# A change to a kernel

A Trainium2 kernel in raw Bass for eight cores. Each change is traced through the code before it is run; then its result is given, and at the end why.

## The inputs

From the reference program:

~~~python
D_MODEL = 1024
BATCH = 1
SEQ = 512
DEPTH = 2
CHUNK = 128
D_SGU = D_MODEL
SGU_GROUPS = 8
SGU_GC = D_SGU // SGU_GROUPS
D_POOL = D_MODEL
POOL_WINDOWS = (2, 4, 8, 16)
POOL_GROUPS = len(POOL_WINDOWS)
POOL_GC = D_POOL // POOL_GROUPS
D_CONV = D_MODEL
CONV_WIDTH = 31
N_BRANCH = 3
D_FF = -(-8 * D_MODEL // (3 * 256)) * 256
EPS = 1e-6
OFF_U = 0
OFF_V = OFF_U + D_SGU
OFF_POOL = OFF_V + D_SGU
OFF_GLU = OFF_POOL + D_POOL
OFF_GATE = OFF_GLU + 2 * D_CONV
D_IN = OFF_GATE + N_BRANCH * D_MODEL
kernel_name = "hybrid_sgu_pool_conv_adaln_block"
_drawn_inputs = setup_inputs
def setup_inputs(seed: int = 0) -> dict:
    key = jax.random.key(seed)
    ks = jax.random.split(key, 32)
    L, D = DEPTH, D_MODEL
    def nrm(k, shape, scale):
        return jax.random.normal(k, shape, dtype=jnp.float32) * scale
    return {
        "x": nrm(ks[0], (BATCH, SEQ, D), 1.0),
        "c": nrm(ks[1], (BATCH, D), 1.0),
        "w_ada": nrm(ks[2], (L, D, 6 * D), 0.5 * D ** -0.5),
        "b_ada": nrm(ks[3], (L, 6 * D), 0.01),
        "g_mix": 1.0 + nrm(ks[4], (L, D), 0.1),
        "w_in": nrm(ks[5], (L, D, D_IN), D ** -0.5),
        "b_in": nrm(ks[6], (L, D_IN), 0.01),
        "sgu_ln_g": 1.0 + nrm(ks[7], (L, D_SGU), 0.1),
        "sgu_ln_b": nrm(ks[8], (L, D_SGU), 0.01),
        "sgu_w_s": nrm(ks[9], (L, SGU_GROUPS, CHUNK, CHUNK), 0.5 * CHUNK ** -0.5),
        "sgu_b_s": 1.0 + nrm(ks[10], (L, SGU_GROUPS, CHUNK), 0.1),
        "w_pa": nrm(ks[11], (L, D_SGU, D), D_SGU ** -0.5),
        "pool_w": nrm(ks[12], (L, POOL_GROUPS, POOL_GC, POOL_GC), POOL_GC ** -0.5),
        "pool_scale": 1.0 + nrm(ks[13], (L, D_POOL), 0.1),
        "w_pb": nrm(ks[14], (L, D_POOL, D), D_POOL ** -0.5),
        "conv_w": nrm(ks[15], (L, CONV_WIDTH, D_CONV), CONV_WIDTH ** -0.5),
        "conv_b": nrm(ks[16], (L, D_CONV), 0.01),
        "conv_ln_g": 1.0 + nrm(ks[17], (L, D_CONV), 0.1),
        "conv_ln_b": nrm(ks[18], (L, D_CONV), 0.01),
        "w_pc": nrm(ks[19], (L, D_CONV, D), D_CONV ** -0.5),
        "w_out": nrm(ks[20], (L, D, D), D ** -0.5),
        "g_ffn": 1.0 + nrm(ks[21], (L, D), 0.1),
        "w_ffn_in": nrm(ks[22], (L, D, 2 * D_FF), D ** -0.5),
        "w_ffn_out": nrm(ks[23], (L, D_FF, D), D_FF ** -0.5),
        "g_final": 1.0 + nrm(ks[24], (D,), 0.1),
    }
def setup_inputs(seed=0):
    import zlib
    import numpy as np
    out = dict(_drawn_inputs(seed))
    spreads = {}
    factors = {'b_ada': 3.554,
     'b_in': 8.0,
     'sgu_ln_g': 8.0,
     'sgu_ln_b': 64.0,
     'sgu_b_s': 3.361,
     'conv_b': 8.0,
     'conv_ln_g': 3.247,
     'conv_ln_b': 42.214,
     'pool_scale': 3.109}
    for name, (base, spread) in spreads.items():
        noise = np.random.default_rng([zlib.crc32(name.encode()), seed]).standard_normal(out[name].shape)
        drawn = base * np.exp(spread * noise) if base else spread * noise
        out[name] = __import__('jax').numpy.asarray(drawn.astype(out[name].dtype))
    for name, factor in factors.items():
        out[name] = (out[name] * factor).astype(out[name].dtype)
    return out
~~~

## The kernel

This version passes the check below. Parts that the changes do not touch are left out, as marked.

~~~python
import concourse.bass as bass
from concourse import mybir
import numpy as np
from contextlib import ExitStack
CORES = 8
P = 128
D = 1024
S = 512
DEPTH = 2
CT = D // P
D_FF = 2816
FT = D_FF // P
CHUNK = 128
OWN = S // CORES
TAPS = 31
PAD = TAPS - 1
ZW = PAD + P
WINDOWS = (2, 4, 8, 16)
EPS = 1e-6
# ... lines 20 to 26 stand in the diff
SPLIT_ROWS = 6
W, E = "W", "E"
TILES = ((W, E), (W,))
IN_BLOCK = {"U": 0, "V": 2, "P": 4, "A": 6, "G": 8, "T0": 10, "T1": 12, "T2": 14}
IN_ROWS = 16
GT_ROW = {2: 16, 5: 18}
ROWS = 32
BLOCKS = (["G0", "A0", "G1", "A1", "V0", "V1", "P0", "P1", "U0", "U1", "T00", "T01", "T10", "PA0", "PA1", "POOL", "T11", "T20",
           "PB0", "PB1", "T21", "PC0", "PC1", "OUT0", "OUT1"]
          + [f"{k}{i}" for i in range(SILU_PAIRS) for k in ("FG", "FU")] + ["FGU", "FO"])
UNITS_OF = {b: 2 for b in BLOCKS} | {"POOL": 1, "FO": FT // 2}
# ... lines 38 to 61 stand in the diff
        for b in BLOCKS:
            out += [("a", *u) for u in ADA_BEFORE.get((l, b), [])]
            out += [("w", l, b, q) for q in range(UNITS_OF[b])]
    return out
STREAM = stream()
WEIGHT_UNITS = [u for u in STREAM if u[0] == "w"]
FIRST, LAST = {}, {}
for _k, (_, _l, _b, _q) in enumerate(WEIGHT_UNITS):
    FIRST.setdefault((_l, _b), 2 * _k)
# ... lines 71 to 76 stand in the diff
        if _b == "PB0":
            RESULTS += [("mean", _l), ("var", _l)]
        RESULTS += [("ada", *u) for u in ADA_AFTER[_l, _b]]
STAGES = {b: n for n, names in enumerate((("G0", "A0", "G1"), ("A1", "V0", "V1", "P0", "P1"),
                                          ("U0", "U1", "T00", "T01", "T10", "PA0", "PA1", "POOL", "T11", "PB0", "PB1"),
                                          ("T20", "T21", "PC0", "PC1", "OUT0", "OUT1"), ("FO",))) for b in names}
FFN_STAGE = 5
WHOLE_H = ("U0", "U1", "T00", "T01", "T10", "T11")
AHEAD = ((3, 6, 6, 6, 2, 6), (6, 6, 6, 6, 4, 6))
AHEAD_LAST = {"PC1": 5, "OUT1": 4}
def stage(b):
    return STAGES.get(b, FFN_STAGE)
def ahead(l, b):
    return min(AHEAD[l][stage(b)], AHEAD_LAST.get(b, LEAD))
def paired(l, b):
    return l == DEPTH - 1 and b not in BOTH_TILES
# ... lines 93 to 96 left out
PLACE = {s: n for n, s in enumerate(SPLIT)}
INSTANCES = []
for _l in range(DEPTH):
    for _b in BLOCKS:
        if _b in BOTH_TILES:
            INSTANCES += [(_l, _b, t) for t in TILES[_l]]
        elif _b in ("POOL", "FO"):
# ... lines 104 to 118 left out
for _l in range(DEPTH):
# ... lines 120 to 131 left out
FIX, COL = {}, {}
_n = 0
for _name, _k in (("c", CT), ("eps", 1), ("valid", 2), ("sel", 40), ("ident", P), ("ones", P), ("mean", P),
                  ("band", 4 * 2 * P), ("mask", 2 * P)):
# ... lines 136 to 140 left out
for _name, _k in (("g_mix", CT), ("g_ffn", CT), ("b_sh_m", CT), ("b_sc_m", CT), ("b_sh_f", CT), ("b_sc_f", CT),
                  ("conv_b", CT), ("conv_g", CT), ("conv_lb", CT), ("pool_scale", CT), ("b_s", 8), ("conv_w", CT * TAPS)):
# ... lines 143 to 148 left out
for _l, _from in ((0, FIRST[0, "A1"]), (1, FIRST[1, "V0"] + 1)):
# ... lines 150 to 152 left out
        for _k in range(_n):
# ... lines 154 to 158 left out
    def at(self, *event):
        return self.h, self.value[event]
    def up(self, *event):
        self.seen += self.unit
        assert self.value[event] == self.seen, (event, self.seen)
        return self.h, self.unit
def trunk(nc, x_in, fixed, cols, brows, ln_rows, final_row, ws, weights, out):
# ... lines 166 to 168 left out
    def place(name, width, dt=f32, offset=None):
        if offset is None:
            offset = top[0]
            top[0] += -(-4 * width // 32) * 32
        return nc.alloc_sbuf_tensor_at(name, [P, width], dt, offset=offset)
# ... lines 174 to 180 left out
    h = {W: place("h", 2 * D, f32r)}
    h_whole = place("h_whole", D, offset=x_e_at)
    r1 = top[0]
    r2, r3, r4 = r1 + 8 * D, r1 + 16 * D, r1 + 24 * D
    h[E] = place("h_e", D, f32r)
    half = place("half", 2 * NB)
    v = {W: place("v_w", D), E: place("v_e", D)}
    p = {W: place("p_w", D), E: place("p_e", D)}
    z = {W: place("z_w", D), E: place("z_e", D)}
    xn_e = place("xn_e", D, offset=r2)
    um, cv = place("um", 2 * D, f32r, r1), place("cv", 2 * D, f32r, r2)
    po, pool_op = place("po", 2 * D, f32r, r3), place("pool_op", 2 * D, f32r, r4)
    mg = place("mg", 2 * D, f32r, r1)
    ff = place("ff", 2 * FT * P, f32r, r1)
    all_of = {kind: place(f"{kind}_all", width, offset=at) for kind, width, at in (
        ("h2", D // 2, h_at), ("um", D // 2, r1), ("cv", D // 2, r2), ("po", D // 2, r3), ("pool", D // 2, r4), ("m", D // 2, r1),
        ("act", FT * OWN, r2))}
    zc = place("zc", CT * ZW)
    acc_at = top[0]
    acc = place("conv", D)
    brow_raw = place("brow_raw", DEPTH * NB, offset=acc_at)
    u = place("u", D)
    gates_at = top[0]
    gates = place("gates", 3 * D)
    ln_gb = place("ln_gb", 2 * D, offset=gates_at)
    g_final = place("g_final", D, offset=gates_at)
    tmp_at = top[0]
# ... lines 208 to 215 stand in the diff
    sel = place("sel", 40, f32r)
    cact = place("cact", CT)
    ada = place("ada", 6 * CT)
    gain = place("gain", 2 * CT)
    bn = place("bn", 2 * 12)
    mv, ms, warm = place("mv", 4), place("ms", 2), place("warm", 1)
    rstd, vstd = place("rstd", 2), place("vstd", 2)
    cstd = place("cstd", P)
    psum = nc.alloc_psum_tensor("psum", [P, 8 * NB], f32)
    def bank(b):
        return psum[:, NB * b:NB * (b + 1)]
    def acc_bank(l, b, t):
        return bank(NUMBER[l, b, t] % BANKS)
    def turn_bank(l, kind, t, h):
        return bank(BANKS + TURN[l, kind, t, h] % 2)
    ADA_BANK, RESULT_BANK = 6, 7
    def blk(t, k, w=NB):
        return t[:, k * w:(k + 1) * w]
    def c1(t, k):
        return t[:, k:k + 1]
    def three(t, a):
        return t.rearrange("p (a t) -> p a t", a=a)
    def hi_slot(s):
        return blk(whi, PLACE[s] % RING, SLOT)
    ident = fix[:, FIX["ident"]:FIX["ident"] + P]
    eps = c1(fix, FIX["eps"])
    mean = fix[:, FIX["mean"]:FIX["mean"] + P]
# ... lines 243 to 246 left out
    def span(l):
        return (0, P) if l == 0 else (P - OWN, OWN)
# ... lines 249 to 264 left out
        at = lo * op.shape[1] // 2 + k * P
        return three(op[:, at:at + n * P], n)
    def operand_of(l, kind):
        return all_of[kind] if whole(l, kind) else OPERAND[kind](l, W)
    def tokens(l, kind, t, src, k, n=4):
        return three(src[:, k * P:(k + n) * P], n)[:, :, P - OWN if compact(l, kind, t) else 0:P]
    def own(l, t, k, n=4):
        o, w = span(l)
        return three(t[:, k * P:(k + n) * P], n)[:, :, o:o + w]
    def modulated_to(l, kind, t):
        return h_whole if (kind, t) == ("h", W) else tmp_b
    def turn_width(kind, h):
        return NB // 2 if kind == "act" and h == SILU_PAIRS else NB
    ctx = ExitStack()
    with ctx:
        def sem(name):
            return ctx.enter_context(nc.semaphore(name))
        def signal(name, events, unit=1):
            return Signal(sem(name), events, unit)
        layers = range(DEPTH)
        first_in, fix_in, cols_in, brow_in, xw_in, xe_in = (sem(n) for n in ("first_in", "fix_in", "cols_in", "brow_in", "xw_in", "xe_in"))
        ws_in, ln_in, final_in, out_done = (sem(n) for n in ("ws_in", "ln_in", "final_in", "out_done"))
        raw_in = [sem(f"raw_in{k}") for k in range(RAW)]
        ws_masked = signal("ws_masked", [(l,) for l in layers])
        consts_ready = sem("consts_ready")
        hi_done = signal("hi_done", [(s,) for s in SPLIT])
        act_read = signal("act_read", [k for k in INSTANCES if (on_act(k[1]) or k[1] == "FGU")
                                       and not (stacked(*k) and k[1][0] == "P")])
        half_moved = signal("half_moved", STACKED)
# ... lines 294 to 300 stand in the diff
        vstd_ready = signal("vstd_ready", [(l, t) for l in layers for t in TILES[l]])
        cstd_ready = signal("cstd_ready", [(l,) for l in layers])
        c_is_hi = signal("c_is_hi", [(0, h) for h in range(2)])
        lo_done = signal("lo_done", [(s,) for s in SPLIT])
        dve_read = signal("dve_read", [k for k in INSTANCES if (not on_act(k[1]) or stacked(*k)) and k != LAST_FO])
        half_used = signal("half_used", [k for k in STACKED if kept(k[1])])
        scaled = signal("scaled", MOD_TURNS)
        z_ready = signal("z_ready", [(0, j, E) for j in range(2)])
        blank = sem("blank")
        brow_ready = sem("brow_ready")
        xn_ready = signal("xn_ready", [(*k, j) for k in NORMS[:-1] for j in range(2)])
        ms_ready = signal("ms_ready", NORMS)
        v_var = signal("v_var", [(l, t) for l in layers for t in TILES[l]])
        v_ready = signal("v_ready", [(l, t) for l in layers for t in TILES[l]])
        op_lo = signal("op_lo", [t for t in SPLIT_TURNS if not whole(*t[:2])])
        um_ready = signal("um_ready", [(l, h) for l in layers for h in range(2)])
        zpad_ready = signal("zpad_ready", [(1,)])
        conv_ready = signal("conv_ready", [(l,) for l in layers])
        centered = signal("centered", [(l,) for l in layers])
# ... lines 320 to 334 stand in the diff
        def raw_arrived(n):
            return raw_in[n % RAW], 16 * (n // RAW + 1)
        UNIT_AT = {}
        wn = 0
        for n, unit in enumerate(STREAM):
            if unit[0] == "w":
                UNIT_AT[2 * wn] = UNIT_AT[2 * wn + 1] = n
                wn += 1
        def raw_slot(s, t=raw):
            return t[:, UNIT_AT[s] % RAW * UNIT + s % 2 * SLOT:UNIT_AT[s] % RAW * UNIT + (s % 2 + 1) * SLOT]
# ... lines 345 to 348 left out
        def _(sp):
# ... lines 350 to 352 left out
            for n, unit in enumerate(STREAM):
                if n == 2:
                    sp.dma_start(x[W][:, :], x_in[0, :, :]).then_inc(xw_in, 16)
                    sp.dma_start(x[E][:, :], x_in[1, :, :]).then_inc(xe_in, 16)
                    sp.dma_start(col[:, :], cols[:, :]).then_inc(cols_in, 16)
                    sp.dma_start(brow_raw[0:2 * ROWS, :], brows[:, :]).then_inc(brow_in, 16)
                if unit == ("w", 0, "A0", 0):
                    sp.dma_start(fix[:, N_FIRST:N_FIX], fixed[:, N_FIRST:N_FIX]).then_inc(fix_in, 16)
                    sp.dma_start(ln_gb[:, :], ln_rows[0:1, :].to_broadcast([P, 2 * D])).then_inc(ln_in, 16)
                    sp.dma_start(wsT[:, :], ws[0, :, :]).then_inc(ws_in, 16)
                if unit == ("w", 0, "FG4", 0):
                    sp.wait_ge(*turn_done.at(0, "m", W, 1))
                    sp.dma_start(ln_gb[:, :], ln_rows[1:2, :].to_broadcast([P, 2 * D])).then_inc(ln_in, 16)
                    sp.dma_start(wsT[:, 0:8 * P], ws[1, :, 0:8 * P]).then_inc(ws_in, 16)
                if unit == ("w", 1, "FG4", 0):
                    sp.wait_ge(*turn_done.at(1, "m", W, 1))
                    sp.dma_start(g_final[:, :], final_row[0:1, :].to_broadcast([P, D])).then_inc(final_in, 16)
                if n >= RAW:
                    if STREAM[n - RAW][0] == "w":
                        sp.wait_ge(*slot_done.at(last_slot_of[n - RAW]))
                    else:
                        sp.wait_ge(*ada_used.at(*STREAM[n - RAW][1:]))
# ... lines 375 to 377 left out
                sp.dma_start(blk(raw, n % RAW, UNIT), weights[n, :, :]).then_inc(raw_in[n % RAW], 16)
# ... lines 379 to 383 left out
        def _(act):
            A = nc.scalar.activation
            state = {"hi": 0}
            def high_parts(upto):
                for s in range(state["hi"], min(upto, SLOTS)):
                    if direct(s):
                        continue
                    act.wait_ge(*raw_arrived(UNIT_AT[s]))
                    if PLACE[s] >= RING:
                        act.wait_ge(*slot_done.at(SPLIT[PLACE[s] - RING]))
                    nc.scalar.copy(hi_slot(s), raw_slot(s)).then_inc(*hi_done.up(s))
                state["hi"] = max(state["hi"], min(upto, SLOTS))
            def move_half(l, b, t):
                k = STACKED.index((l, b, t))
                if k >= 2:
                    prev = STACKED[k - 2]
                    act.wait_ge(*(half_used if kept(prev[1]) else dve_read).at(*prev))
                nc.scalar.copy(blk(half, k % 2)[P - OWN:P, :], acc_bank(l, b, t)[0:OWN, :]).then_inc(*half_moved.up(l, b, t))
# ... lines 402 to 411 stand in the diff
                        ada_rows(al, vec)
                high_parts(LAST[l, b] + ahead(l, b) + 1)
            def block_is_done(l, b):
                ahead_of(l, b)
                act.wait_ge(*slot_done.at(LAST[l, b]))
            def function(l, b, t, to, func):
# ... lines 418 to 424 left out
            def root(l, kind, t):
                n = 1 if t == E else 0
                act.wait_ge(*ms_ready.at(l, kind, t))
                A(c1(rstd, n), c1(ms, n), ACT.Sqrt, bias=eps).then_inc(*std_ready.up(l, kind, t))
            def modulated_hi(l, kind, t, h_):
                act.wait_ge(*scaled.at(l, kind, t, h_))
                nc.scalar.copy(operand(l, kind, t, HI, 4 * h_), tokens(l, kind, t, modulated_to(l, kind, t), 4 * h_)).then_inc(*op_hi.up(l, kind, t, h_))
            def plain_hi(l, kind, h_):
                n = turn_width(kind, h_) // P
                act.wait_ge(*turn_done.at(l, kind, W, h_))
                nc.scalar.copy(operand(l, kind, W, HI, 4 * h_, n),
                               tokens(l, kind, W, turn_bank(l, kind, W, h_), 0, n)).then_inc(*op_hi.up(l, kind, W, h_))
            def gate_rows(l, b):
                for al, vec, j in ADA_AFTER[l, b]:
                    if vec in GT_ROW:
                        act.wait_ge(*ada_summed.at(al, vec, j))
                        nc.scalar.copy(blk(gt[vec], j), bank(RESULT_BANK)).then_inc(*gt_ready.up(al, vec, j))
            act.wait_ge(first_in, 16)
            A(cact[:, :], fix[:, FIX["c"]:FIX["c"] + CT], ACT.Silu).then_inc(consts_ready, 1)
            nc.scalar.copy(sel[:, :], fix[:, FIX["sel"]:FIX["sel"] + 40]).then_inc(consts_ready, 1)
# ... lines 445 to 448 left out
            for l in range(DEPTH):
                nc.scalar.copy(brow[l][0:2 * ROWS, :], brow_raw[0:2 * ROWS, l * NB:(l + 1) * NB]).then_inc(consts_ready, 1)
            ada_rows(*ADA_FIRST[1])
            for l in range(DEPTH):
# ... lines 453 to 459 left out
                def z_columns(j):
                    for t in TILES[l]:
# ... lines 462 to 464 left out
                        nc.scalar.copy(to, of).then_inc(*z_moved.up(l, "z", t, j))
# ... lines 466 to 489 left out
                for j in range(2):
                    block_is_done(l, f"P{j}")
                    nc.scalar.copy(blk(p[W], j), acc_bank(l, f"P{j}", W)).then_inc(*act_read.up(l, f"P{j}", W))
# ... lines 493 to 517 left out
                passed_on("PA0")
                passed_on("PA1")
                block_is_done(l, "POOL")
                for j in range(2):
                    if stacked(l, "POOL", j):
                        move_half(l, "POOL", j)
                    else:
                        nc.scalar.copy(blk(tmp_a, j), acc_bank(l, "POOL", j)).then_inc(*act_read.up(l, "POOL", j))
                gate_rows(l, "POOL")
                for j in range(2):
                    act.wait_ge(*turn_done.at(l, "po", W, j))
                    for c in range(4):
                        i = A(operand(l, "po", W, HI, 4 * j + c, 1), tokens(l, "po", W, turn_bank(l, "po", W, j), c, 1), ACT.Copy,
                              scale=column(l, "pool_scale", 4 * j + c))
                    i.then_inc(*op_hi.up(l, "po", W, j))
                gate(1, 1)
                gate(2, 0)
                act.wait_ge(*centered.at(l))
                A(own(l, tmp_b, 0, CT), own(l, acc, 0, CT), ACT.Square).then_inc(*sq_ready.up(l))
                o, n = span(l)
                act.wait_ge(*var_done.at(l))
                A(cstd[:, 0:n], bank(RESULT_BANK)[:, 0:n], ACT.Sqrt, bias=eps).then_inc(*cstd_ready.up(l))
                passed_on("PB0")
                act.wait_ge(*c_norm.at(l))
                for k in range(CT):
                    to = operand(l, "cv", W, HI, k, 1) if whole(l, "cv") else own(l, tmp_b, k, 1)
                    A(to, own(l, acc, k, 1), ACT.Silu,
                      bias=column(l, "conv_lb", k), scale=column(l, "conv_g", k)).then_inc(*silu_ready.up(l, k))
                for j in range(0 if whole(l, "cv") else 2):
                    act.wait_ge(*silu_ready.at(l, 4 * j + 3))
                    nc.scalar.copy(operand(l, "cv", W, HI, 4 * j), own(l, tmp_b, 4 * j)).then_inc(*c_is_hi.up(l, j))
                passed_on("PB1")
                gate(2, 1)
                passed_on("PC0")
                if not stacked(l, "PC1", W):
                    passed_on("PC1")
                    plain_hi(l, "m", 0)
                else:
                    high_parts(LAST[l, "PC1"] + LEAD + 1)
                    plain_hi(l, "m", 0)
                    passed_on("PC1")
                high_parts(LAST[l, "PC1"] + RING + 1)
                plain_hi(l, "m", 1)
                A(warm[:, :], eps, ACT.Sqrt)
                passed_on("OUT0")
                passed_on("OUT1")
# ... lines 564 to 595 left out
        def _(dve):
# ... lines 597 to 602 left out
            def feed(upto):
                while state["unit"] < len(STREAM) and state["slot"] < upto:
                    n = state["unit"]
                    if STREAM[n][0] == "a":
                        state["unit"] += 1
                        continue
                    s = state["slot"]
                    if not direct(s):
                        dve.wait_ge(*hi_done.at(s))
                        V.tensor_tensor(lo_slot(s), raw_slot(s), hi_slot(s).bitcast(f32),
                                        ALU.subtract).then_inc(*lo_done.up(s))
                    conv(s)
                    state["slot"] += 1
                    if state["slot"] % 2 == 0:
                        state["unit"] += 1
            def feed_block(l, b):
                feed(LAST[l, b] + ahead(l, b))
            def ada_columns(al, vec):
                a = ada[:, vec * CT:(vec + 1) * CT]
# ... lines 622 to 629 stand in the diff
                    at = al * N_COL + COL[name]
                    then(V.tensor_scalar(g, a, 1.0, None, ALU.add))
                    then(V.tensor_tensor(g, g, col[:, at:at + CT], ALU.mult))
            def after(l, b):
                for al, vec, _ in ADA_AFTER[l, b]:
                    if vec not in GT_ROW:
                        ada_columns(al, vec)
            def sum_half(l, b, t, to, signal_it=True):
                k = STACKED.index((l, b, t))
                dve.wait_ge(*half_moved.at(l, b, t))
                V.tensor_tensor(to, acc_bank(l, b, t)[P - OWN:P, :], blk(half, k % 2)[P - OWN:P, :],
                                ALU.add).then_inc(*dve_read.up(l, b, t))
            def kept_sum(l, b, t):
                to = blk(half, STACKED.index((l, b, t)) % 2)[P - OWN:P, :]
# ... lines 644 to 654 left out
            def normalize(l, kind, t, to):
                n = 1 if t == E else 0
                then(V.bn_aggr(mv[:, 2 * n:2 * n + 2], bn[:, 12 * n:12 * n + 12]))
                V.scalar_tensor_tensor(out=c1(ms, n), in0=c1(mv, 2 * n), scalar=c1(mv, 2 * n), in1=c1(mv, 2 * n + 1),
                                       op0=ALU.mult, op1=ALU.add).then_inc(*ms_ready.up(l, kind, t))
                dve.wait_ge(*std_ready.at(l, kind, t))
                then(V.reciprocal(c1(rstd, n), c1(rstd, n)))
                for j in range(2 if to is not None else 0):
                    V.tensor_scalar(blk(to, j), blk(x[t], j), c1(rstd, n), None, ALU.mult).then_inc(*xn_ready.up(l, kind, t, j))
# ... lines 664 to 694 left out
            def conv(s):
# ... lines 696 to 715 left out
                if past == 2 * TAPS:
                    dve.wait_ge(conv_step, state["conv"])
                    V.memset(c1(bn, 0), 0.0).then_inc(*conv_ready.up(l))
            def mask_mixing(l):
# ... lines 720 to 722 left out
                for k in range(len(TILES[l])):
                    w3 = three(blk(wsT, k, 8 * P), 8)
                    mask = fix[:, FIX["mask"] + k * P:FIX["mask"] + (k + 1) * P]
                    i = V.tensor_tensor(w3, w3, three(mask, 1).to_broadcast([P, 8, P]), ALU.mult)
                i.then_inc(*ws_masked.up(l))
            def residual(l, b, j, vec):
                t, r = (j, rows(l)) if b == "FO" else (W, rows(l))
                dve.wait_ge(*gt_ready.at(l, vec, j))
                to = blk(tmp_b, j)[r, :]
                if (l, b, t) == LAST_FO:
                    dve.wait_ge(*half_moved.at(l, b, t))
                    moved = blk(half, STACKED.index((l, b, t)) % 2)[r, :]
# ... lines 735 to 740 left out
                else:
                    V.tensor_tensor(to, acc_bank(l, b, t)[r, :], blk(gt[vec], j)[r, :], ALU.mult).then_inc(*dve_read.up(l, b, t))
                    dve.wait_ge(*dve_read.at(l, b, t))
                then(V.tensor_tensor(blk(x[W], j)[r, :], blk(x[W], j)[r, :], to, ALU.add))
                then(statistics(W, 0, j))
            for l in range(DEPTH):
                V.memset(brow[l][2 * ROWS:P, :].bitcast(f32), 0.0).then_inc(brow_ready, 1)
# ... lines 748 to 754 stand in the diff
                    i = statistics(t, 1 if t == E else 0, j)
                then(i)
                normalize(0, "n1", t, xn_e if t == E else tmp_a)
            dve.wait_ge(consts_ready, 2 + DEPTH)
            for l in range(DEPTH):
                lo = brow[l][ROWS:2 * ROWS, :]
                V.tensor_tensor(lo, brow_raw[ROWS:2 * ROWS, l * NB:(l + 1) * NB], lo.bitcast(f32),
                                ALU.subtract).then_inc(brow_ready, 1)
            dve.wait_ge(cols_in, 16)
            for al, vec in ADA_FIRST:
                ada_columns(al, vec)
            for l in range(DEPTH):
# ... lines 767 to 771 left out
                feed(FIRST[l, "G0"] + ahead(l, "G0"))
                if l:
                    V.memset(three(zc[:, :], CT)[:, :, 0:PAD], 0.0).then_inc(*zpad_ready.up(1))
                for j in range(2):
                    feed_block(l, f"G{j}")
                    for k, t in enumerate(TILES[l]):
# ... lines 778 to 780 left out
                    for k, t in enumerate(TILES[l]):
# ... lines 782 to 810 left out
                for j in range(2):
# ... lines 812 to 817 left out
                    for k, t in list(enumerate(TILES[l]))[j:j + 1]:
# ... lines 819 to 824 left out
                        V.tensor_tensor(vt, vt, ln_gb[rt, D:2 * D], ALU.add).then_inc(*v_ready.up(l, t))
# ... lines 826 to 848 left out
                def branch(br, j):
# ... lines 850 to 860 left out
                    if br:
                        i = V.tensor_tensor(blk(gates, j)[r, :], blk(gates, j)[r, :], g, ALU.add)
# ... lines 863 to 867 left out
                feed_block(l, "POOL")
                for j in range(2):
                    function_input(l, "POOL", j, blk(tmp_a, j))
                after(l, "POOL")
                feed_block(l, "T11")
                for j in range(0 if whole(l, "po") else 2):
                    dve.wait_ge(*op_hi.at(l, "po", W, j))
                    for c in range(4):
                        ct = 4 * j + c
                        i = V.scalar_tensor_tensor(out=operand(l, "po", W, LO, ct, 1),
                                                   in0=tokens(l, "po", W, turn_bank(l, "po", W, j), c, 1),
                                                   scalar=column(l, "pool_scale", ct),
                                                   in1=operand(l, "po", W, HI, ct, 1).bitcast(f32), op0=ALU.mult, op1=ALU.subtract)
                    i.then_inc(*op_lo.up(l, "po", W, j))
                function_input(l, "T11", W, blk(gates, 3))
                after(l, "T11")
# ... lines 884 to 889 stand in the diff
                V.tensor_tensor(a3, a3, three(bank(RESULT_BANK)[:, 0:n], 1).to_broadcast([P, CT, n]),
                                ALU.subtract).then_inc(*centered.up(l))
                feed_block(l, "PB0")
                dve.wait_ge(*cstd_ready.at(l))
                then(V.reciprocal(cstd[:, 0:n], cstd[:, 0:n]))
                V.tensor_tensor(a3, a3, three(cstd[:, 0:n], 1).to_broadcast([P, CT, n]), ALU.mult).then_inc(*c_norm.up(l))
                branch(1, 0)
                after(l, "PB0")
                feed_block(l, "PB1")
# ... lines 899 to 903 left out
                after(l, "PB1")
                feed_block(l, "T21")
                function_input(l, "T21", W, blk(gates, 5))
                after(l, "T21")
                branch(2, 0)
                after(l, "PC0")
                feed_block(l, "PC1")
                if stacked(l, "PC1", W):
# ... lines 912 to 958 left out
        def _(pe):
# ... lines 960 to 1006 left out
            def gemm(l, b, operands, ready, bias=None, between={}, apart=False):
                if b not in ADA_IN_GAP:
                    ada_units(l, b)
                for t in operands:
                    free_bank(l, b, t)
                    if bias is not None:
                        k = bias + 20 * stacked(l, b, t)
                        pe.matmul(acc_bank(l, b, t), c1(sel, k).to_broadcast([P, P]), brow[l][:, :], start=True, stop=False)
                def slot(q, t, op):
                    for k in range(2):
                        kt = 2 * q + k
                        first, last = (q == 0, q == 3) if paired(l, b) else (kt == 0, kt == CT - 1)
                        i = products(l, b, t, acc_bank(l, b, t), op, kt, FIRST[l, b] + q, k, NB, first and bias is None, last)
                    return i
                order = [[(q, t) for t in operands] for q in range(4)]
                if apart:
                    order = [[(q, W)] for q in range(4)] + [[(q, E)] for q in range(4)]
                for group in order:
                    for q, t in group:
                        if q % 2 == 0 and ready:
                            pe.wait_ge(*ready[t][q // 2])
                        if t == W:
                            slot_ready(FIRST[l, b] + q)
                        i = slot(q, t, operands[t])
                    if t == list(operands)[-1]:
                        i.then_inc(*slot_done.up(FIRST[l, b] + q))
                    if q in between:
                        between[q]()
                for al, vec, j in ADA_AFTER[l, b]:
                    ada_sum(al, vec, j)
            def ada_unit(l, vec, q):
                k = VECTORS.index((l, vec))
                if q == 0 and k:
                    pe.wait_ge(*ada_kept.at(*VECTORS[k - 1]))
# ... lines 1041 to 1050 stand in the diff
                    ada_unit(al, vec, q)
            def free_result(*use):
                n = RESULTS.index(use)
                if n:
                    prev = RESULTS[n - 1]
                    if prev[0] == "mean":
                        pe.wait_ge(*centered.at(prev[1]))
                    elif prev[0] == "var":
                        pe.wait_ge(*cstd_ready.at(prev[1]))
                    elif prev[2] in GT_ROW:
                        pe.wait_ge(*gt_ready.at(*prev[1:]))
# ... lines 1062 to 1077 stand in the diff
                    return (scaled if kind == "h2" else op_hi).at(l, kind, t, j)
                return op_lo.at(l, kind, t, j)
            def halves(l, kind, t=W):
                return [operand_ready(l, kind, t, j) for j in range(2)]
            def w_in(l, b, tiles, **more):
                gemm(l, b, {t: h_whole if paired(l, b) else h[t] for t in tiles}, {t: halves(l, "h", t) for t in tiles}, IN_BLOCK[b[:-1]] + int(b[-1]), **more)
            def channel_mean(src, n, o):
                for ct in range(CT):
                    i = pe.matmul(bank(RESULT_BANK)[:, 0:n], mean, src[:, ct * P + o:ct * P + o + n], start=ct == 0, stop=ct == CT - 1)
# ... lines 1087 to 1093 stand in the diff
                for t in TILES[l]:
                    if l == 0:
                        al, vec = ADA_FIRST[0 if t == W else 1]
                        for q in range(VEC_UNITS):
                            ada_unit(al, vec, q)
                        if t == E:
                            for al, vec in ADA_FIRST:
                                ada_sum(al, vec)
# ... lines 1102 to 1104 left out
                if l == 0:
                    pe.wait_ge(brow_ready, 2 * DEPTH)
                    pe.wait_ge(blank, 3)
                w_in(l, "G0", TILES[l], apart=l == 0)
                w_in(l, "A0", TILES[l])
# ... lines 1110 to 1113 left out
                w_in(l, "G1", TILES[l], between={1: lambda: z_turns(0)})
                w_in(l, "A1", TILES[l])
                w_in(l, "V0", TILES[l])
                z_turns(1)
                w_in(l, "V1", TILES[l])
                w_in(l, "P0", TILES[l])
# ... lines 1120 to 1140 left out
                for j in range(2):
                    start_turn(l, "pool", W, j)
                    for c in range(4):
                        ct = 4 * j + c
                        for k, t in enumerate(TILES[l]):
# ... lines 1146 to 1149 left out
                for j in range(2):
                    gemm(l, f"PA{j}", {W: operand_of(l, "um")}, {W: halves(l, "um")})
                for al, vec, q in ADA_BEFORE.get((l, "POOL"), []):
                    ada_unit(al, vec, q)
                for j in range(2):
                    s = FIRST[l, "POOL"] + j
                    free_bank(l, "POOL", j)
                    slot_ready(s)
                    pe.wait_ge(*operand_ready(l, "pool", W, j))
                    for g in range(2):
                        for k in range(2):
                            i = products(l, "POOL", j, blk(acc_bank(l, "POOL", j), g, 2 * P), operand_of(l, "pool"), 4 * j + 2 * g + k,
                                         s, 2 * g + k, 2 * P, k == 0 or paired(l, "POOL"), k == 1 or paired(l, "POOL"))
                    i.then_inc(*slot_done.up(s))
                for al, vec, j in ADA_AFTER[l, "POOL"]:
                    ada_sum(al, vec, j)
                def po_turns():
# ... lines 1167 to 1184 stand in the diff
                    transposes(l, "m", W, j, blk(gates, j))
                for j in range(2):
                    gemm(l, f"PC{j}", {W: operand_of(l, "cv")}, {W: [silu_ready.at(l, 4 * k + 3) if whole(l, "cv") else c_is_lo.at(l, k) for k in range(2)]}, between={2: lambda: m_turn(0)} if j else {})
                for j in range(2):
                    gemm(l, f"OUT{j}", {W: operand_of(l, "m")}, {W: halves(l, "m")}, between={} if j else {1: lambda: m_turn(1)})
                ada_units(l, "FG0")
                for j in range(2):
# ... lines 1192 to 1197 left out
                for i in range(SILU_PAIRS):
                    gemm(l, f"FG{i}", {W: operand_of(l, "h2")}, {W: halves(l, "h2")})
                    if i:
                        act_turn(i - 1)
                    gemm(l, f"FU{i}", {W: operand_of(l, "h2")}, None)
                gemm(l, "FGU", {W: operand_of(l, "h2")}, None)
# ... lines 1204 to 1206 left out
                def ff_rows(kt, j):
                    s = FIRST[l, "FO"] + kt
                    return products(l, "FO", j, acc_bank(l, "FO", j), operand_of(l, "act"), kt, s, j, NB,
                                    kt == 0, kt == FT - 1)
                for kt in range(FT if l == DEPTH - 1 else FT - SPLIT_ROWS):
                    if kt == 4:
                        act_turn(SILU_PAIRS)
                    if kt % 4 == 0:
                        pe.wait_ge(*operand_ready(l, "act", W, kt // 4))
# ... lines 1216 to 1218 left out
                    i.then_inc(*slot_done.up(FIRST[l, "FO"] + kt))
                if l == DEPTH - 1:
                    break
                for kt in range(FT - SPLIT_ROWS, FT):
                    if kt % 4 == 0:
                        pe.wait_ge(*operand_ready(l, "act", W, kt // 4))
# ... lines 1225 to 1227 left out
                for kt in range(FT - SPLIT_ROWS, FT):
                    ff_rows(kt, 1).then_inc(*slot_done.up(FIRST[l, "FO"] + kt))
# ... lines 1230 to 1249 left out
def kernel(x, c, w_ada, b_ada, g_mix, w_in, b_in, sgu_ln_g, sgu_ln_b, sgu_w_s, sgu_b_s, w_pa, pool_w, pool_scale,
# ... lines 1251 to 1284 left out
        for vec, row in GT_ROW.items():
# ... lines 1286 to 1288 left out
    sel = np.zeros((P, 40), f)
    for k in range(20):
        sel[k, k] = sel[ROWS + k, k] = 1.0
        sel[k, 20 + k] = sel[ROWS + k, 20 + k] = 0.5
    arrays = []
    for core in range(CORES):
# ... lines 1295 to 1299 left out
        for tile, s0 in ((0, e0 + P), (1, e0)):
            for a in range(0, P, OWN):
                for b in range(0, P, OWN):
                    s, t = s0 + a, e0 + P + b
                    if s >= 0 and s // CHUNK == t // CHUNK:
                        part = sgu_w_s[:, :, t % CHUNK:t % CHUNK + OWN, s % CHUNK:s % CHUNK + OWN]
                        ws[:, a:a + OWN, tile, :, b:b + OWN] = part.transpose(0, 3, 1, 2)
        first = (e0 + P) % CHUNK
        col = np.concatenate([np.concatenate([
# ... lines 1309 to 1319 left out
    args = [nc.dram_tensor(k, a.shape, _mybir.dt.float32, kind="ExternalInput").ap() for k, a in arrays[0].items()]
    args.append(nc.dram_tensor("y_out", (OWN, D), _mybir.dt.float32, kind="ExternalOutput").ap())
# ... lines 1322 to 1324 left out
~~~

## The check

Each version is built for the chip and then run in the instruction-level simulator with its race detector on. The run must end, and the outputs must be finite and agree with the reference within bounds. A version can fail by a data race, a semaphore race, a deadlock, NaN or inf, wrong values, a read of memory that it has not written, or a refusal by the build. The simulator fills memory that was never written with NaN and refuses most reads of bytes that still belong to an earlier tile.

## Change 1, to the kernel above

~~~diff
--- before.py
+++ after.py
@@ -20,7 +20,7 @@
 NB = 512
 UNIT = 2048
 SLOT = UNIT // 2
-RAW = 9
+RAW = 10
 RING = 7
 LEAD = RING - 1
 SILU_PAIRS = 5
@@ -38,24 +38,26 @@
 BOTH_TILES = ("V0", "V1", "P0", "P1", "G0", "A0", "G1", "A1")
 SH_M, SC_M, GT_M, SH_F, SC_F, GT_F = range(6)
 VEC_UNITS = 4
+QUARTER = D // 4
+KEPT = 3
 ADA_BEFORE = {(0, "G0"): [(0, SH_M, q) for q in range(4)] + [(0, SC_M, q) for q in range(4)]}
 for _l, _vector, _blocks in (
         (0, (0, GT_M), ("A0", "A0", "G1", "G1")), (0, (0, SH_F), ("A1", "A1", "V0", "V1")),
         (0, (0, SC_F), ("P0", "P0", "P1", "U0")), (0, (1, SH_M), ("U1", "T00", "T01", "T10")),
-        (0, (1, SC_M), ("PA0", "PA1", "POOL", "T11")), (0, (0, GT_F), ("FG0",) * 4), (1, (1, GT_M), ("G0",) * 4),
-        (1, (1, SH_F), ("A1", "V1", "P1", "U1")), (1, (1, SC_F), ("T01", "PA0", "POOL", "T20")), (1, (1, GT_F), ("FG0",) * 4)):
+        (0, (1, SC_M), ("PA0", "PA1", "POOL", "T11")), (0, (1, SC_F), ("T20", "PB0", "PB1", "T21")),
+        (0, (1, GT_F), ("PC0", "PC1", "OUT0", "OUT1")), (0, (0, GT_F), ("FG0",) * 4), (1, (1, GT_M), ("G0",) * 4),
+        (1, (1, SH_F), ("A1", "V1", "P1", "U1"))):
     for _q, _b in enumerate(_blocks):
         ADA_BEFORE.setdefault((_l, _b), []).append((*_vector, _q))
 ADA_FIRST = [(0, SH_M), (0, SC_M)]
 ADA_IN_GAP = ("G0", "FG0")
 ADA_AFTER = {(_l, _b): [] for _l in range(DEPTH) for _b in BLOCKS}
-for _l in range(DEPTH):
-    for _k, _b in enumerate(BLOCKS):
-        for _al, _v, _q in ADA_BEFORE.get((_l, _b), []):
-            if _q == VEC_UNITS - 1 and (_l, _b) != (0, "G0"):
-                ADA_AFTER[_l, BLOCKS[_k + 1]].append((_al, _v, 0))
-                if _v in GT_ROW:
-                    ADA_AFTER[_l, BLOCKS[_k + 2]].append((_al, _v, 1))
+for _l, _vector, _blocks in (
+        (0, (0, GT_M), ("A1", "V0")), (0, (0, SH_F), ("P0",)), (0, (0, SC_F), ("U1",)), (0, (1, SH_M), ("PA0",)),
+        (0, (1, SC_M), ("T20",)), (0, (0, GT_F), ("FU0", "FG1")), (0, (1, SC_F), ("FG3",)), (1, (1, GT_M), ("A0", "G1")),
+        (1, (1, GT_F), ("V0", "V1")), (1, (1, SH_F), ("T00",))):
+    for _q, _b in enumerate(_blocks):
+        ADA_AFTER[_l, _b].append((*_vector, _q))
 def stream():
     out = []
     for l in range(DEPTH):
@@ -71,6 +73,7 @@
     LAST[_l, _b] = 2 * _k + 1
 SLOTS = 2 * len(WEIGHT_UNITS)
 VECTORS = [(l, v) for _, l, v, q in (u for u in STREAM if u[0] == "a") if q == 0]
+SUMS = [(*v, 0) for v in ADA_FIRST] + [u for _l in range(DEPTH) for _b in BLOCKS for u in ADA_AFTER[_l, _b]]
 RESULTS = [("ada", *v, 0) for v in ADA_FIRST]
 for _l in range(DEPTH):
     for _b in BLOCKS:
@@ -208,8 +211,8 @@
     tmp_a, tmp_b = place("tmp_a", D), place("tmp_b", D)
     sig = place("sig", 4 * NB, offset=tmp_at)
     gt = {GT_M: place("gt_m", D), GT_F: place("gt_f", D)}
-    ada_part = place("ada_part", 2 * NB)
-    pair = place("pair", 2)
+    ada_part = place("ada_part", KEPT * QUARTER)
+    quad = place("quad", 4)
     wsT = place("ws_t", 2 * 8 * P)
     fix, col = place("fix", N_FIX), place("col", DEPTH * N_COL)
     brow = [place(f"brow{l}", NB, f32r) for l in range(DEPTH)]
@@ -294,7 +297,7 @@
         op_hi = signal("op_hi", [t for t in SPLIT_TURNS if not (whole(*t[:2]) and t[1] == "h2")])
         z_moved = signal("z_moved", [t for t in TURNS if t[1] == "z"])
         ada_kept = signal("ada_kept", VECTORS)
-        gt_ready = signal("gt_ready", [(l, vec, h) for l, vec in VECTORS if vec in GT_ROW for h in range(2)])
+        gt_ready = signal("gt_ready", [u for u in SUMS if u[1] in GT_ROW])
         sq_ready = signal("sq_ready", [(l,) for l in layers])
         silu_ready = signal("silu_ready", [(l, k) for l in layers for k in range(CT)])
         std_ready = signal("std_ready", NORMS)
@@ -320,15 +323,15 @@
         c_norm = signal("c_norm", [(l,) for l in layers])
         c_is_lo = signal("c_is_lo", [(0, h) for h in range(2)])
         merged = signal("merged", [(l, j) for l in layers for j in range(2)])
-        pair_ready = sem("pair_ready")
-        ada_read = signal("ada_read", [k for k in VECTORS if k[1] not in GT_ROW])
+        quad_ready = sem("quad_ready")
+        ada_read = signal("ada_read", [u[:2] for u in SUMS if u[1] not in GT_ROW])
         conv_step = sem("conv_step")
         dve_step = sem("dve_step")
         y_ready = sem("y_ready")
         slot_done = signal("slot_done", [(s,) for s in range(SLOTS)])
         turn_done = signal("turn_done", TURNS)
         ada_used = signal("ada_used", [u[1:] for u in STREAM if u[0] == "a"])
-        ada_summed = signal("ada_summed", [(l, vec, h) for l, vec in VECTORS for h in range(2 if vec in GT_ROW else 1)])
+        ada_summed = signal("ada_summed", SUMS)
         mean_done = signal("mean_done", [(l,) for l in layers])
         var_done = signal("var_done", [(l,) for l in layers])
         fo_half = signal("fo_half", [(0,)])
@@ -402,10 +405,10 @@
             def ada_rows(l, vec):
                 k = VECTORS.index((l, vec))
                 act.wait_ge(*ada_used.at(l, vec, VEC_UNITS - 1))
-                if k >= 2:
-                    pl, pv = VECTORS[k - 2]
+                if k >= KEPT:
+                    pl, pv = VECTORS[k - KEPT]
                     act.wait_ge(*ada_summed.at(pl, pv, 1 if pv in GT_ROW else 0))
-                nc.scalar.copy(blk(ada_part, k % 2), bank(ADA_BANK)).then_inc(*ada_kept.up(l, vec))
+                nc.scalar.copy(blk(ada_part, k % KEPT, QUARTER), bank(ADA_BANK)[:, 0:QUARTER]).then_inc(*ada_kept.up(l, vec))
             def ahead_of(l, b):
                 for al, vec, q in ADA_BEFORE.get((l, b), []):
                     if q == VEC_UNITS - 1 and (al, vec) not in ADA_FIRST:
@@ -622,8 +625,8 @@
                 bias = {SH_M: "b_sh_m", SC_M: "b_sc_m", SH_F: "b_sh_f", SC_F: "b_sc_f"}[vec]
                 at = al * N_COL + COL[bias]
                 dve.wait_ge(*ada_summed.at(al, vec, 0))
-                summed = bank(RESULT_BANK)[:, 0:CT].rearrange("p (c h) -> p h c", h=2)
-                V.tensor_tensor(three(a, 2), summed, three(col[:, at:at + CT], 2), ALU.add).then_inc(*ada_read.up(al, vec))
+                summed = bank(RESULT_BANK)[:, 0:CT].rearrange("p (c j) -> p j c", j=4)
+                V.tensor_tensor(three(a, 4), summed, three(col[:, at:at + CT], 4), ALU.add).then_inc(*ada_read.up(al, vec))
                 dve.wait_ge(*ada_read.at(al, vec))
                 if vec in (SC_M, SC_F):
                     g, name = (gain[:, 0:CT], "g_mix") if vec == SC_M else (gain[:, CT:2 * CT], "g_ffn")
@@ -748,7 +751,7 @@
             for t in (v[E], p[E], z[E]):
                 V.memset(t[0:P - OWN, :], 0.0).then_inc(blank, 1)
             dve.wait_ge(first_in, 16)
-            V.tensor_tensor(pair[:, :], ident[:, 0:P:64], ident[:, 32:P:64], ALU.add).then_inc(pair_ready, 1)
+            V.tensor_copy(quad[:, :], ident[:, 0:P:32]).then_inc(quad_ready, 1)
             for t, arrived in ((W, xw_in), (E, xe_in)):
                 dve.wait_ge(arrived, 16)
                 for j in range(2):
@@ -884,6 +887,7 @@
                 feed_block(l, "T20")
                 function_input(l, "T20", W, blk(gates, 4))
                 after(l, "T20")
+                feed(FIRST[l, "PB0"] + ahead(l, "T20") + 2)
                 o, n = span(l)
                 a3 = own(l, acc, 0, CT)
                 dve.wait_ge(*mean_done.at(l))
@@ -1041,10 +1045,10 @@
                 n = STREAM.index(("a", l, vec, q))
                 pe.wait_ge(*raw_arrived(n))
                 w = blk(raw, n % RAW, UNIT)
-                for j in range(4):
-                    half, odd = divmod(j, 2)
-                    i = pe.matmul(bank(ADA_BANK)[32 * j:32 * j + 32, :], c1(cact, 2 * q + odd).to_broadcast([P, 32]),
-                                  blk(w, 2 * odd + half), start=q == 0, stop=q == VEC_UNITS - 1)
+                for kt in (2 * q, 2 * q + 1):
+                    for j in range(4):
+                        i = pe.matmul(bank(ADA_BANK)[32 * j:32 * j + 32, 0:QUARTER], c1(cact, kt).to_broadcast([P, 32]),
+                                      blk(w, 4 * (kt % 2) + j, QUARTER), start=kt == 0, stop=kt == CT - 1)
                 i.then_inc(*ada_used.up(l, vec, q))
             def ada_units(l, b):
                 for al, vec, q in ADA_BEFORE.get((l, b), []):
@@ -1062,16 +1066,18 @@
                     else:
                         pe.wait_ge(*ada_read.at(*prev[1:3]))
             def ada_sum(l, vec, j=0):
-                part = blk(ada_part, VECTORS.index((l, vec)) % 2)
+                part = blk(ada_part, VECTORS.index((l, vec)) % KEPT, QUARTER)
                 free_result("ada", l, vec, j)
                 pe.wait_ge(*ada_kept.at(l, vec))
                 if vec in GT_ROW:
-                    pe.matmul(bank(RESULT_BANK), c1(pair, j).to_broadcast([P, P]), part, start=True, stop=False)
-                    pe.matmul(bank(RESULT_BANK), c1(sel, GT_ROW[vec] + j).to_broadcast([P, P]), brow[l][:, :],
-                              start=False, stop=True).then_inc(*ada_summed.up(l, vec, j))
+                    pe.matmul(bank(RESULT_BANK), c1(sel, GT_ROW[vec] + j).to_broadcast([P, P]), brow[l][:, :], start=True, stop=False)
+                    for k in range(2):
+                        i = pe.matmul(blk(bank(RESULT_BANK), k, QUARTER), c1(quad, 2 * j + k).to_broadcast([P, P]), part,
+                                      start=False, stop=k == 1)
+                    i.then_inc(*ada_summed.up(l, vec, j))
                 else:
-                    for c in range(4):
-                        i = pe.matmul(blk(bank(RESULT_BANK), c, 2), blk(part, c, P), pair[:, 0:2], start=True, stop=True)
+                    for c in range(2):
+                        i = pe.matmul(blk(bank(RESULT_BANK), c, 4), blk(part, c, P), quad[:, 0:4], start=True, stop=True)
                     i.then_inc(*ada_summed.up(l, vec, 0))
             def operand_ready(l, kind, t, j):
                 if whole(l, kind):
@@ -1087,7 +1093,7 @@
                 return i
             pe.wait_ge(first_in, 16)
             pe.wait_ge(consts_ready, 1)
-            pe.wait_ge(pair_ready, 1)
+            pe.wait_ge(quad_ready, 1)
             for l in range(DEPTH):
                 if l:
                     ada_units(l, "G0")
@@ -1167,18 +1173,19 @@
                     for j in range(2):
                         pe.wait_ge(*(dve_read if stacked(l, "POOL", j) else act_read).at(l, "POOL", j))
                         transposes(l, "po", W, j, blk(tmp_a, j))
+                o, n = span(l)
+                def average():
+                    pe.wait_ge(*conv_ready.at(l))
+                    free_result("mean", l)
+                    channel_mean(acc, n, o).then_inc(*mean_done.up(l))
                 def variance():
                     free_result("var", l)
                     pe.wait_ge(*sq_ready.at(l))
                     channel_mean(tmp_b, n, o).then_inc(*var_done.up(l))
                 w_in(l, "T11", (W,), between={2: po_turns})
                 w_in(l, "T20", (W,))
-                o, n = span(l)
-                pe.wait_ge(*conv_ready.at(l))
-                free_result("mean", l)
-                channel_mean(acc, n, o).then_inc(*mean_done.up(l))
-                gemm(l, "PB0", {W: operand_of(l, "po")}, {W: halves(l, "po")}, between={2: variance})
-                gemm(l, "PB1", {W: operand_of(l, "po")}, {W: halves(l, "po")})
+                gemm(l, "PB0", {W: operand_of(l, "po")}, {W: halves(l, "po")}, between={1: average})
+                gemm(l, "PB1", {W: operand_of(l, "po")}, {W: halves(l, "po")}, between={0: variance})
                 w_in(l, "T21", (W,))
                 def m_turn(j):
                     pe.wait_ge(*merged.at(l, j))
~~~

### Trace

1. The hunks in order.
 - `RAW` 9→10: one more 8192-byte slot, and one more `raw_in` semaphore.
 - `ADA_BEFORE` and `ADA_AFTER`: SC_F and GT_F of layer 1 are loaded in layer 0, and sums are listed by hand.
 - `SUMS` orders `ada_summed`, `gt_ready` and `ada_read`.
 - `ada_part` goes from 2×512 to 3×256 columns; `pair` becomes `quad`, [128, 4].
 - `ada_rows`: ring of three, 256 columns of bank 6.
 - `ada_columns`: new column order. DVE fills `quad` from `ident`.
 - A new DVE `feed(FIRST[l, "PB0"] + ahead(l, "T20") + 2)` ahead of the `mean_done` wait.
 - `ada_unit` and `ada_sum`: new matmul shapes in banks 6 and 7.
 - PE: `average` moves into PB0 after q=1, and `variance` into PB1 after q=0.

2. Space. Growth is 8192 − 1024 = 7168 bytes. The placements of `raw`, the hi ring and `x` are in left-out lines, so the total cannot be strictly formed. Assuming raw 81920, hi ring 7×4096 = 28672, x 8192, with low parts written in the raw slots, then adding h 8192, r1..r4 32768, zc 5056, conv 4096, u 4096, gates 12288, tmp 8192, gt 8192, ada_part 3072, quad 32, wsT 8192, fix 6880, col 2688, brow 4096 and about 1216 of small tiles, the sum is about 227840. The Trainium skill's SBUF page gives 224 KiB = 229376 bytes active, and about 208 KiB once the descriptor scratch is taken. The same estimate for the earlier version is 220672, above 208 KiB, and it was built, so 208 KiB is not its limit. No overflow is shown, though the margin is thin.

3. `ada_unit`. A unit has 2048 columns, two k-tiles of 1024. `blk(w, 4 * (kt % 2) + j, QUARTER)` starts at (kt%2)·1024 + 256j. For q=0: kt 0 and 1; for q=3: kt 6 and 7. Quadrant j of bank 6 therefore accumulates output columns 256j..256j+255 over all eight k-tiles. `start=kt == 0` fires once per quadrant. Does j=1's start erase j=0's bits? The skill's PSUM page says the cleared zero region is the bank times the quadrants written, so it does not.

4. `ada_sum`, column form. With `quad[:,0:4]` holding identity columns 0, 32, 64 and 96, out[m, j] = part[32j, 128c+m], which is channel tile 2j+c, stored at column 4c+j. `"p (c j) -> p j c"` with j=4 reads it as (j, c), and `three(a, 4)` writes index 2j+c. These agree. Both starts in one bank are harmless because neither group accumulates.

5. `ada_sum`, row form. The bias matmul starts over 512 columns and sets the bits; each 256-column matmul then adds quarter 2j+k. Only k=1 carries stop, but stop has no observable effect on hardware, and the group's last write carries it. The values are right. `quad` is written by DVE before `quad_ready`, which PE waits for at its start.

6. The ring of three. VECTORS run: SHM0, SCM0, GTM0, SHF0, SCF0, SHM1, SCM1, SCF1, GTF1, GTF0, GTM1, SHF1.
 - k=3 reuses slot 0 after the SHM0 sum.
 - k=7 (SCF1) reuses slot 1 after SCF0, summed after U1.
 - k=9 (GTF0) takes slot 0 after SCM1, summed after T20.
 - k=10 (GTM1) takes slot 1 after SCF1, summed after layer 0's FG3.
 - k=11 takes slot 2 after the second GTF1 sum, made after layer 1's V1; its copy belongs to U1, which is later.

 No cycle appears. The `after` and `gate_rows` calls for P0, FG3 and V1 are in left-out lines.

7. Overwrites. SCF1's sum after FG3 rewrites the shared `gain` and `ada` columns. FG gemms wait for the h2 operand, derived from `scaled`, so layer 0's use is earlier. GTF1's copies into `gt[GT_F]` follow layer 1's V0, which depends on layer 0's residual. Both close.

8. Bank 7 order. RESULTS puts mean and var at PB0. No ada sum follows PB0 or PB1 in either layer, so moving `variance` into PB1 keeps that order. Mean waits for the SCM1 or SHF1 read, var waits for `centered`, and the next sum waits for `cstd_ready`.

9. The new feed, layer 0. `ahead(0, "T20")` is min(AHEAD[0][3]=6, LEAD=6) = 6. Write F = FIRST[0, "PB0"]; T20 directly precedes PB0, so LAST[0, "T20"] = F−1. `feed` converts slots below `upto` = F+8, so its last slot is F+7, and for each split slot it does `dve.wait_ge(*hi_done.at(s))`. Earlier, `feed_block(l, "T20")` stopped below F−1+6 = F+5. The new call needs `hi_done` for F+5, F+6 and F+7.

10. Does ACT supply them in time? For T20, `high_parts(LAST[l, b] + ahead(l, b) + 1)` has the exclusive bound F−1+6+1 = F+6, so its last slot is F+5. After `gate(2, 0)` ACT does `act.wait_ge(*centered.at(l))`. The next printed request for high parts is `passed_on("PB0")`, after `centered`, `var_done` and the Sqrt. ACT is a strict FIFO, so F+6 and F+7 are not copied before `centered` is met.

11. `centered` is raised by the DVE subtract, which stands after `dve.wait_ge(*mean_done.at(l))` and after the new feed. DVE sits in the feed at `hi_done` of F+6, and ACT sits at `centered`. PE cannot break this: it does PB0 q=0 and q=1, runs `average` once `conv_ready` is up, and can finish PB0 with slots F..F+3, but no PE signal makes ACT pass `centered`. This is a closed cycle of ACT and DVE.

12. Escapes. The hi ring itself would allow it: F+7 needs only `slot_done` of F, which PE reaches before `average`. What is missing is ACT's issue. Could F+6 and F+7 be `direct`? The definition is left out. They are PB1's third and fourth slots in layer 0, where `op_lo` for "po" is produced and operands are split, while whole-precision treatment appears tied to layer 1. The body of `gate` is also left out, and could hold a larger request. Nothing printed shows either escape. In layer 1 the slots may be direct, but layer 0 comes first.

13. Weighing. The arithmetic and ring changes close. Space is estimated to fit, with an uncertain limit. The fault on every schedule is DVE waiting for high parts of F+6 that ACT issues only after `centered`, which DVE raises later. The forecast is a deadlock in layer 0 around PB0, with the left-out `gate` and `direct` as the remaining doubt.

Verdict before the run: it deadlocks (chance of passing: 27 in 100).

### Result

The version deadlocked.

~~~text
DeadlockException: Deadlock detected!
simulate(): machine quiescent with 14 timeline(s) still parked — deadlock:
  Core 0: ACT waits for DVE, DVE waits for ACT.
  Core 0: ACT is stuck at I-854 (Activation, kernel.py:539): centered (Sem150) is 0 and must be >= 1. DVE I-2321 (TensorTensor, kernel.py:894) would add 1, but comes 2 instructions after I-2317, where DVE is stuck; 1 more instruction would add to it.
  Core 0: DVE is stuck at I-2317 (TensorTensor, kernel.py:615): hi_done (Sem122) is 64 and must be >= 65. ACT I-859 (TensorC
~~~

## Trying a fix

Steps 9 to 11 found this cycle: DVE at 615 needs `hi_done` 65 against 64, and ACT at 539 needs `centered`, raised at 894. The repair here is to end the early feed at the slot ACT has copied, F+5. Dropping `+ 2` gives the bound F+6; no extra ACT wait is needed.

~~~diff
--- before.py
+++ after.py
@@ -888,5 +888,5 @@
                 function_input(l, "T20", W, blk(gates, 4))
                 after(l, "T20")
-                feed(FIRST[l, "PB0"] + ahead(l, "T20") + 2)
+                feed(FIRST[l, "PB0"] + ahead(l, "T20"))
                 o, n = span(l)
                 a3 = own(l, acc, 0, CT)
~~~

The feed now ends with F+5, exactly ACT's bound for T20, and still goes one slot past `feed_block`. PE needs F and F+1 for `average` and F+4 for `variance`, so ACT can pass `var_done` before DVE's PB0 feed needs F+6. Nothing is added to space or counts. The risk is a later fault that this one hid, in the left-out hooks for FG3 or V1, or in the new bank 6 and 7 groups. Chance of passing: 77 in 100.

The patched version passed the check.

The run confirms that the bound F+6 cures the cycle and that no second fault hid behind it; the patched version was not run on a chip. It gives up the early low parts of F+6 and F+7. ACT's request for high parts ahead of its `centered` wait was the other place to mend. "before DVE's PB0 feed needs F+6" is false: that feed may already be parked at F+6 while ACT passes `var_done`.

## Why change 1 failed

The deciding rule is from the code: each engine meets its waits in program order. What DVE asks for ahead of the subtract that raises `centered` must therefore be something that ACT issues ahead of its wait for `centered`. Before the change DVE fed only below F+5 there, and ACT's bound for T20 was F+6, so every slot that DVE asked for there was one that ACT issues before its wait for `centered`.

The Trainium skill's page on hangs lists an unsatisfiable set of waits among the causes, and its PSUM page calls the ScalarE and VectorE queues strict FIFO, so a chip would hang too (not run).

The trace in hindsight. The forecast was right, and steps 9 to 11 decided it; their bounds recount correctly.

Step 12 is false where it says "whole-precision treatment appears tied to layer 1", if that means direct slots. `FIRST[0, "PB0"]` is 70 counted over `BLOCKS`, so slot F+6 is 76, and the message makes it the 65th high part: 12 earlier layer 0 slots raise no `hi_done` (13 if the stuck slot were F+7). On the likelier reading F+6 itself is not direct, so the escape that step 12 asks about was not there.

The first run rules out a request in `gate` that would have supplied the stuck slot, and the build passed, which settles the space doubt of step 2. Step 2 rested on assumed sizes; its sums 227840 and 220672 recount. The patched version's pass bears out, for the change as a whole, what steps 3 to 8 found of the sums, the ring of three and the order in bank 7; no hunk was tested alone.

To carry over. When a consumer engine's prefetch is moved ahead of a signal that it raises itself, compare its bound with the last item that the producer engine issues before waiting for that signal.
